# A change to a kernel

A Trainium2 kernel in raw Bass. Each change is traced through the code before it is run; then its result is given, and at the end why.

## The inputs

From the reference program:

~~~python
D_MODEL = 1024
BATCH = 1
SEQ = 1024
DEPTH = 1
DEC_BATCH = 1
DEC_SEQ = 256
PAST_LEN = 128
ATTN_WIDTH = D_MODEL // 2
RWKV_WIDTH = D_MODEL - ATTN_WIDTH
ATTN_HEADS = 4
ATTN_QK_DIM = ATTN_WIDTH // (2 * ATTN_HEADS)
ATTN_V_DIM = 2 * ATTN_QK_DIM
RWKV_HEAD = 64
RWKV_HEADS = RWKV_WIDTH // RWKV_HEAD
DECAY_LORA = 32
AAA_LORA = 32
GATE_LORA = 96
ATTN_COLS = 3 * ATTN_WIDTH
RWKV_COLS = 3 * RWKV_WIDTH + 2 * DECAY_LORA + 2 * AAA_LORA + GATE_LORA
IN_COLS = ATTN_COLS + RWKV_COLS
RWKV_SPLITS = tuple(int(s) for s in np.cumsum([RWKV_WIDTH] * 3 + [DECAY_LORA] * 2 + [AAA_LORA] * 2 + [GATE_LORA])[:-1])
N_EXPERTS = 16
EXPERT_FF = 2 * D_MODEL
CAPACITY_FACTOR = 2
Q_BLOCK = 128
NORM_EPS = 1e-6
GN_EPS = 64e-5
kernel_name = 'hybrid_diffattn_rwkv7_ec_encoder'
_drawn_inputs = setup_inputs
def setup_inputs(seed: int = 0) -> dict:
    key = jax.random.key(seed)
    ks = jax.random.split(key, 32)
    nrm = lambda i, shape, s: jax.random.normal(ks[i], shape, jnp.float32) * s
    L = DEPTH
    return {
        'x_prompt': nrm(0, (BATCH, SEQ, D_MODEL), 1.0),
        'x_sample': nrm(1, (DEC_BATCH, DEC_SEQ, D_MODEL), 1.0),
        'norm1_g': 1.0 + nrm(2, (L, D_MODEL), 0.02),
        'w_in': nrm(3, (L, D_MODEL, IN_COLS), D_MODEL ** -0.5),
        'lambda_qk': nrm(4, (L, 4, ATTN_QK_DIM), 0.1),
        'subln_g': 1.0 + nrm(5, (L, ATTN_V_DIM), 0.02),
        'shift_mu': jax.random.uniform(ks[6], (L, 2, RWKV_COLS), jnp.float32, 0.0, 0.5),
        'w0': jax.random.uniform(ks[7], (L, 2, RWKV_WIDTH), jnp.float32, -6.0, -0.5),
        'w2': nrm(8, (L, 2, DECAY_LORA, RWKV_WIDTH), 0.1 * DECAY_LORA ** -0.5),
        'a0': nrm(9, (L, 2, RWKV_WIDTH), 0.1),
        'a2': nrm(10, (L, 2, AAA_LORA, RWKV_WIDTH), 0.1 * AAA_LORA ** -0.5),
        'g2': nrm(11, (L, GATE_LORA, RWKV_WIDTH), GATE_LORA ** -0.5),
        'k_k': 0.85 + nrm(12, (L, RWKV_WIDTH), 0.02),
        'k_a': 1.0 + nrm(13, (L, RWKV_WIDTH), 0.02),
        'r_k': nrm(14, (L, RWKV_HEADS, RWKV_HEAD), 0.1),
        'lnx_w': 1.0 + nrm(15, (L, RWKV_WIDTH), 0.02),
        'lnx_b': nrm(16, (L, RWKV_WIDTH), 0.02),
        'w_out': nrm(17, (L, D_MODEL, D_MODEL), D_MODEL ** -0.5),
        'norm2_g': 1.0 + nrm(18, (L, D_MODEL), 0.02),
        'w_router': nrm(19, (L, D_MODEL, N_EXPERTS), D_MODEL ** -0.5),
        'w_gate': nrm(20, (L, N_EXPERTS, D_MODEL, EXPERT_FF), D_MODEL ** -0.5),
        'w_up': nrm(21, (L, N_EXPERTS, D_MODEL, EXPERT_FF), D_MODEL ** -0.5),
        'w_down': nrm(22, (L, N_EXPERTS, EXPERT_FF, D_MODEL), EXPERT_FF ** -0.5),
        'final_g': 1.0 + nrm(23, (D_MODEL,), 0.02),
    }
def setup_inputs(seed=0):
    import zlib
    import numpy as np
    out = dict(_drawn_inputs(seed))
    spreads = {}
    factors = {'lambda_qk': 5.417,
     'subln_g': 3.793,
     'w2': 8.0,
     'a0': 3.12,
     'a2': 3.612,
     'k_k': 5.205,
     'k_a': 4.886,
     'lnx_w': 4.621,
     'lnx_b': 7.245,
     'norm2_g': 4.31,
     'final_g': 2.903}
    for name, (base, spread) in spreads.items():
        noise = np.random.default_rng([zlib.crc32(name.encode()), seed]).standard_normal(out[name].shape)
        drawn = base * np.exp(spread * noise) if base else spread * noise
        out[name] = __import__('jax').numpy.asarray(drawn.astype(out[name].dtype))
    for name, factor in factors.items():
        out[name] = (out[name] * factor).astype(out[name].dtype)
    return out
~~~

## The kernel

This version passes the check below. Parts that the changes do not touch are left out, as marked.

~~~python
import math
from contextlib import ExitStack
import concourse.bass as bass
from concourse import mybir
import numpy as np
P = 128
D = 1024
KD = D // P
T0, T1 = 1024, 256
NT = T0 + T1
NTT = NT // P
HEADS_A = 4
AW = 512
RW = 512
RT = RW // P
LORA = 128
GATE = 96
IN_COLS = 3 * AW + 3 * RW + LORA + GATE
ZT = 3 * RT + 2
C = 64
NE = 16
# ... lines 22 to 28 left out
CHUNKS = ((0, 512), (512, 512), (1024, 256))
F_R, F_K, F_V, F_KK, F_SIG, F_IC, F_BONUS, F_GATE = 0, 4, 8, 12, 16, 24, 32, 36
N_FEAT = 40
P_MU = 0
P_W0 = P_MU + 2 * ZT
P_A0 = P_W0 + 2 * RT
P_KK = P_A0 + 2 * RT
P_KA = P_KK + RT
P_RK = P_KA + RT
P_LW = P_RK + RT
P_LB = P_LW + RT
N_PAR = P_LB + RT
BIAS_W = T0 + T0 - P
def build(nc, tokens, gains, sub_g, w_in, lam_qk, par, w2, a2, g2, w_out, w_router,
# ... lines 43 to 49 left out
    feat = nc.dram_tensor("feat", (N_FEAT, P, NT), F32).ap()
    resid = nc.dram_tensor("resid", (NT, D), F32).ap()
    h2 = nc.dram_tensor("h2", (NT, D), F32).ap()
    with ExitStack() as ctx:
        def sb(name, shape, dt=F32):
            return ctx.enter_context(nc.sbuf_tensor(name, shape, dt))
        ident = sb("ident", [P, P])
        onesbd = sb("onesbd", [P, P])
# ... lines 58 to 60 left out
        pars = sb("pars", [P, N_PAR])
        muc = sb("muc", [P, ZT])
        cst = sb("cst", [P, 4])
# ... lines 64 to 69 left out
        def at(off, *dims):
            n = int(np.prod(dims))
            v = arena[:, off:off + n]
            if len(dims) == 1:
                return v
            if len(dims) == 2:
                return v.rearrange("p (a b) -> p a b", b=dims[1])
            if len(dims) == 3:
                return v.rearrange("p (a b c) -> p a b c", b=dims[1], c=dims[2])
            return v.rearrange("p (a b c d) -> p a b c d", b=dims[1], c=dims[2], d=dims[3])
        F16 = mybir.dt.float16
        W_SCALE = 256.0
        Q_SCALE = 0.125
        PRODUCTS = ((0, 0), (0, 1), (1, 0))
        A_, B_, C_, D_ = 0, 10240, 20480, 25600
        E_ = D_ + ZT * NT
        hT2 = at(A_, KD * NT).bitcast(F16).rearrange("p (w k n) -> p w k n", w=2, k=KD)
        qk = at(B_, KD, NT)
        vt = at(C_, NTT, AW)
        zt = at(D_, ZT, NT)
        wraw = [at(B_ + (KD - 2 + b) * NT, KD * P) for b in range(2)]
# ... lines 91 to 97 stand in the diff
        g1 = at(D_ + 5 * D, D)
        wv = at(D_ + 8 * D, KD * AW)
        wv2 = at(D_ + 8 * D + KD * AW, KD * AW).bitcast(F16).rearrange("p (w m) -> p w m", w=2)
        assert D_ + 8 * D + 2 * KD * AW <= E_
        ps = ctx.enter_context(nc.psum_tensor("ps", [P, 8 * 512], F32))
        carry = sb("carry", [P, 4])
        def bank(b, n=512):
            return ps[:, b * 512:b * 512 + n]
        sems = {}
        def sem(name):
            sems[name] = ctx.enter_context(nc.semaphore(name))
            return sems[name]
        consts_in = sem("consts_in")
        tables_in = sem("tables_in")
        eps_ready = sem("eps_ready")
        x_in = [sem(f"x_in{b}") for b in range(2)]
# ... lines 114 to 130 left out
        with nc.Block() as block:
            @block.sync
            def _(sp):
                sp.dma_start(ident[:, :], c_mask[:, 0:P]).then_inc(consts_in, 16)
                sp.dma_start(g1, gains[0:1, :].partition_broadcast(P)).then_inc(consts_in, 16)
                for b in range(2):
                    sp.dma_start(xt[:, b], tokens[b * P:(b + 1) * P, :]).then_inc(x_in[b], 16)
                sp.dma_start(pars[:, :], par).then_inc(consts_in, 16)
                sp.dma_start(wv.rearrange("p (k n) -> p k n", n=AW), w_in[:, 2 * AW:3 * AW].rearrange("(k p) n -> p k n", p=P)).then_inc(wv_in, 16)
                with sp.Fori(1, NTT // 2) as j:
                    for b in range(2):
                        sp.wait_ge(x_free[b], j)
                        sp.dma_start(xt[:, b], tokens[ds((2 * j + b) * P, P), :]).then_inc(x_in[b], 16)
# ... lines 144 to 146 left out
                sp.dma_start(onesbd[:, :], c_mask[:, P:2 * P]).then_inc(tables_in, 16)
                sp.dma_start(subg[:, :], sub_g.partition_broadcast(P)).then_inc(tables_in, 16)
                sp.dma_start(causal[:, :, :].rearrange("p a b -> p (a b)"),
                             c_mask[:, 2 * P:2 * P + 4 * C]).then_inc(tables_in, 16)
                sp.dma_start(lvl[:, :, :, :].rearrange("p a b c -> p (a b c)"),
                             c_mask[:, 2 * P + 4 * C:2 * P + (4 + 2 * len(LEVELS)) * C]).then_inc(tables_in, 16)
                sp.dma_start(lamr[:, 0:256], lam_qk.partition_broadcast(P)).then_inc(tables_in, 16)
# ... lines 154 to 174 left out
            def _(act):
                act.wait_ge(eps_ready, 1)
                def pair(j):
                    for b in range(2):
# ... lines 179 to 181 left out
                        act.activation(small[:, 2 + b:3 + b], small[:, b:b + 1], ACT.Sqrt,
                                       bias=cst[:, 0:1], scale=1.0 / D).then_inc(rms_ready, 1)
# ... lines 184 to 195 left out
                def weights_hi(n, b):
                    act.wait_ge(w_in_in[b], 16 * n + 16)
                    act.activation(wb2[:, b, 0], wraw[b], ACT.Copy, scale=W_SCALE).then_inc(w_in_hi, 1)
# ... lines 199 to 216 left out
                def keep_qk(j, b, more):
# ... lines 218 to 220 left out
                    act.activation(qk[:, 2 * j + b, :], ps[:, b * 2048:b * 2048 + NT], ACT.Copy,
                                   scale=(Q_SCALE if 2 * j + b < HEADS_A else 1.0) / W_SCALE).then_inc(proj_out, 1)
# ... lines 223 to 226 left out
            def _(v):
# ... lines 228 to 253 left out
                def weights_lo(j, b):
                    v.wait_ge(w_in_hi, 2 * j + b + 2)
                    v.scalar_tensor_tensor(wb2[:, b, 1], wraw[b], W_SCALE, wb2[:, b, 0],
                                           ALU.mult, ALU.subtract).then_inc(w_in_split, 1)
# ... lines 258 to 270 left out
                with v.Fori(0, ZT // 2) as j:
                    for b in range(2):
# ... lines 273 to 278 left out
                        for step in range(3):
                            for o, c, n in ((1, 0, T0), (T0 + 2, T0, T1)):
                                dst = zt[:, ds(2 * j + b, 1), c:c + n].rearrange("p a b -> p (a b)")
                                if step == 0:
                                    v.tensor_scalar(dst, zpad[:, b, o:o + n], small[:, 8:9], None, ALU.mult)
                                else:
                                    src = zpad[:, b, o - 1:o - 1 + n] if step == 1 else zpad[:, b, o + 1:o + 1 + n]
# ... lines 286 to 294 left out
            def _(pe):
# ... lines 296 to 325 left out
                def project(b):
                    for o, c in CHUNKS:
                        for k in range(KD):
                            for n, (w, x) in enumerate(PRODUCTS):
# ... lines 330 to 334 left out
                    pe.wait_ge(w_in_split, b + 2)
                    project(b)
                with pe.Fori(1, ZT // 2 + 4) as j:
                    for b in range(2):
# ... lines 339 to 446 stand in the diff
                                    lamr[:, 128 * n + 64:128 * n + 128], ALU.mult)
# ... lines 448 to 485 stand in the diff
                v.tensor_scalar(cst[:, 2:3], small[:, 20:21], -LAMBDA_INIT, None, ALU.add)
        bias = [at(E_ + 2 * KD * P, BIAS_W)] + [at(A_ + 4096 + h * BIAS_W, BIAS_W) for h in range(HEADS_A - 1)]
        assert 4096 + (HEADS_A - 1) * BIAS_W <= B_ - A_
        bias_in = sem("bias_in")
        more_bias_in = sem("more_bias_in")
        sc = at(D_ + 2 * NT, 2, 2, T0)
        pd = at(D_ + 2 * NT + 4 * T0, 2, T0)
        pdT = at(D_ + 2 * NT + 6 * T0, 2, KD, P)
        oraw = at(D_ + 2 * NT + 8 * T0, HEADS_A, NTT, P)
        ojunk = at(A_ + 2048, P)
        ostat = at(A_ + 2048 + P, 3, HEADS_A * NTT)
        NR = 5
# ... lines 498 to 512 left out
        with nc.Block() as block:
# ... lines 514 to 568 left out
            def _(act):
                def probs(u):
                    n = units[u][2]
                    for m in range(2):
                        act.wait_ge(scores_read, 2 * u + m + 1)
                        act.activation(sc[:, u % 2, m, 0:n], sc[:, u % 2, m, 0:n], ACT.Exp,
                                       bias=srow[:, u % NR, m:m + 1],
# ... lines 576 to 598 left out
                act.activation(ostat[:, 1], ostat[:, 0], ACT.Sqrt, bias=cst[:, 0:1],
                               scale=1.0 / P).then_inc(act_small, 1)
# ... lines 601 to 649 left out
        yacc = at(B_ + RT * NT, RT, NT)
# ... lines 651 to 738 left out
        with nc.Block() as block:
# ... lines 740 to 900 left out
            def _(v):
                def items(x):
# ... lines 903 to 942 left out
                def step(g):
# ... lines 944 to 968 left out
                    for c in range(2):
# ... lines 970 to 975 left out
                        for d in range(2):
# ... lines 977 to 980 left out
                            first = tokens_of(g, d) + place(d, c) * C
# ... lines 982 to 1004 left out
                    v.drain().then_inc(state_ready[d], 1)
                    blocks(0, d)
                v.wait_ge(zeroed, 1)
                for g in range(NG):
# ... lines 1009 to 1016 stand in the diff
        o8 = D_ + (KD + 2) * D
        x6 = at(o8, 2, D)
        ot2 = at(o8 + 2 * D, 2 * KD * P).bitcast(F16).rearrange("p (b x k n) -> p b x k n", b=2, x=2, k=KD)
        h6 = at(o8 + 4 * D, 2, D)
        hT6 = at(o8 + 6 * D, 2, KD, P)
        o9 = o8 + 8 * D
        wr = at(o9, KD, NE)
        g2n = at(o9 + KD * NE, D)
        junk6 = at(o9 + KD * NE + D, D)
        logit = at(o9 + KD * NE + 2 * D, NTT, NE)
# ... lines 1027 to 1116 stand in the diff
        ring = [at(A_ + n * WCH, WCH) for n in range(RING)]
        ot_ready = sem("ot_ready")
        out_psum = sem("out_psum")
        x2_ready = sem("x2_ready")
# ... lines 1121 to 1140 left out
        with nc.Block() as block:
            @block.sync
            def _(sp):
# ... lines 1144 to 1151 left out
                with sp.Fori(0, NTT // 2 - 1) as j:
                    for b in range(2):
                        store(j, b)
                        sp.wait_ge(x2_stored[b], 16 * j + 16)
                        sp.dma_start(x6[:, b], tokens[ds((2 * j + b + 2) * P, P), :]).then_inc(x6_in[b], 16)
# ... lines 1157 to 1162 left out
            def _(pool):
                with pool.Fori(0, NTT // 2) as j:
                    for b in range(2):
                        pool.wait_ge(out_psum, 2 * j + b + 1)
                        src = qk[:, :, ds((2 * j + b) * P, P)]
                        pool.tensor_copy(ot2[:, b, 0], src)
                        pool.drain()
                        pool.tensor_tensor(ot2[:, b, 1], src, ot2[:, b, 0], ALU.subtract).then_inc(ot_ready, 1)
# ... lines 1171 to 1177 stand in the diff
                            ins = pe.matmul(bank(2 * b + half), ot2[:, b, x, k],
                                            wo2[:, k, w, half * 512:(half + 1) * 512],
                                            start=(k == 0 and n == 0), stop=(k == KD - 1 and n == 2))
                    return ins
                def turn(t, b):
                    pe.wait_ge(h6_ready, t + 1)
                    for k in range(KD):
                        o = (4 + k // 4) * 512 + (k % 4) * P
                        ins = pe.transpose(ps[:, o:o + P], h6[:, b, k * P:(k + 1) * P], ident[:, :])
# ... lines 1187 to 1209 left out
                for t in range(NTT):
                    if t >= 2:
                        pe.wait_ge(affT_read, t - 1)
                    pe.transpose(ps[0:NE, (t % 2) * 512:(t % 2) * 512 + P], logit[:, t], ident[:, :]).then_inc(affT_psum, 1)
            @block.scalar
            def _(act):
                act.drain().then_inc(logit_read, 1)
                def root(t, b):
                    act.wait_ge(x2_ready, t + 1)
                    act.activation(junk6, x6[:, b], ACT.Square, accum_out=small[:, b:b + 1])
                    act.drain()
                    act.activation(small[:, 2 + b:3 + b], small[:, b:b + 1], ACT.Sqrt,
                                   bias=cst[:, 0:1], scale=1.0 / D).then_inc(rms6_ready, 1)
                def keep(t, b):
# ... lines 1224 to 1227 left out
                    act.copy(logit[:, ds(t, 1)].rearrange("p a b -> p (a b)"),
                             bank(6, NE)).then_inc(logit_read, 1)
                root(0, 0)
                with act.Fori(0, NTT // 2 - 1) as j:
                    for b in range(2):
                        keep(j * 2 + b, b)
                        root(j * 2 + (b + 1), 1 - b)
                keep(NTT - 2, 0)
                root(NTT - 1, 1)
# ... lines 1237 to 1240 left out
                for t in range(NTT):
                    act.wait_ge(affT_psum, t + 1)
                    act.copy(aff[:, t * P:(t + 1) * P],
                             ps[0:NE, (t % 2) * 512:(t % 2) * 512 + P]).then_inc(affT_read, 1)
            @block.vector
# ... lines 1246 to 1252 stand in the diff
                        v.wait_ge(x6_in[b], 16 * j + 16)
                        v.scalar_tensor_tensor(x6[:, b], ps[:, b * 1024:(b + 1) * 1024], 1.0 / W_SCALE,
                                               x6[:, b], ALU.mult, ALU.add).then_inc(x2_ready, 1)
                        v.wait_ge(rms6_ready, 2 * j + b + 1)
                        v.reciprocal(small[:, 4 + b:5 + b], small[:, 2 + b:3 + b])
                        v.drain()
                        v.wait_ge(h6_stored[b], 16 * j + 16)
                        v.scalar_tensor_tensor(h6[:, b], x6[:, b], small[:, 4 + b:5 + b], g2n,
                                               ALU.mult, ALU.mult).then_inc(h6_ready, 1)
# ... lines 1262 to 1292 left out
        NFT = FF // P
# ... lines 1294 to 1323 left out
        with nc.Block() as block:
# ... lines 1325 to 1367 left out
            def _(pe):
# ... lines 1369 to 1399 left out
                def down(e):
                    pe.wait_ge(y_gated, e + 1)
                    for c in range(8):
# ... lines 1403 to 1413 left out
                        for f in range(2):
                            n = 2 * c + f
                            for i, (pw, px) in enumerate(PASSES):
                                first, last = n == 0 and i == 0, n == NFT - 1 and i == 2
# ... lines 1418 to 1479 left out
            def _(v):
                def lo(k, e, pieces):
                    for q in pieces:
                        v.wait_ge(w_hi, NP * NK * e + (NP * k + q + 1))
                        v.scalar_tensor_tensor(split[k % SPLIT][:, WCH + q * PW:WCH + (q + 1) * PW],
                                               ring[k % RING][:, q * PW:(q + 1) * PW], W_SCALE,
                                               split[k % SPLIT][:, q * PW:(q + 1) * PW],
                                               ALU.mult, ALU.subtract).then_inc(w_split, 1)
# ... lines 1488 to 1500 left out
                def expert(e, last):
# ... lines 1502 to 1505 left out
                    for n in range(NFT):
# ... lines 1507 to 1514 left out
                        v.tensor_tensor(hid2[:, 1, n], h32[:, n % 2], hid2[:, 0, n], ALU.subtract).then_inc(hid_ready, 1)
# ... lines 1516 to 1557 left out
                    lo(k, 0, range(NP))
                with again(v, 0, NE - 1) as e:
                    expert(e, False)
                expert(NE - 1, True)
# ... lines 1562 to 1568 stand in the diff
        with nc.Block() as block:
            @block.sync
# ... lines 1571 to 1579 stand in the diff
                sp.wait_ge(out_stored, 16 * NTT)
# ... lines 1581 to 1594 stand in the diff
                    v.drain()
                    v.scalar_tensor_tensor(xf[:, t], xf[:, t], small[:, 32 + t:33 + t], gf,
                                           ALU.mult, ALU.mult).then_inc(yf_ready, 1)
def masks():
# ... lines 1599 to 1603 left out
        before = row < col if d == 0 else row > col
        cols += [before, before | (row == col)]
    for d in range(2):
        for m in LEVELS:
            same = row // (2 * m) == col // (2 * m)
            first, second = (row, col) if d == 0 else (col, row)
# ... lines 1610 to 1645 left out
~~~

## The check

Each version is built for the chip and then run in the instruction-level simulator with its race detector on. The run must end, and the outputs must be finite and agree with the reference within bounds. A version can fail by a data race, a semaphore race, a deadlock, NaN or inf, wrong values, a read of memory that it has not written, or a refusal by the build. The simulator fills memory that was never written with NaN and refuses most reads of bytes that still belong to an earlier tile.

## Change 1, to the kernel above

~~~diff
--- before.py
+++ after.py
@@ -91,7 +91,7 @@
         wraw3 = [w.rearrange("p (k n) -> p k n", n=P) for w in wraw]
         wb2 = at(E_, 2 * KD * P).bitcast(F16).rearrange("p (b w m) -> p b w m", b=2, w=2)
         zpad = at(E_ + 2 * KD * P, 2, NT + 3)
-        loraw = at(E_, 4 * RW)
+        loraw = at(E_, RW)
         xt = at(D_, 2, D)
         hb = at(D_ + 2 * D, 2, D)
         junk = at(D_ + 4 * D, D)
@@ -339,108 +339,176 @@
                         pe.wait_ge(w_in_split, 2 * j + b + 2)
                         pe.wait_ge(proj_out, 2 * j + b - 1)
                         project(b)
-        sq = at(A_, 2, NT)
-        oba = at(A_ + 2 * NT, 2, NT)
+        sqk = at(A_, 2, NT)
+        rk = at(A_ + 2 * NT, 2, NT)
         obv = at(A_ + 4 * NT, 2, NT)
-        tmp = at(A_ + 6 * NT, 2, NT)
+        oba = [at(E_ + 2 * KD * P, 4, 512), at(A_ + 6 * NT, 4, 512)]
+        krs = at(A_ + 6 * NT + 4 * 512, RT, NTT, 2)
+        assert 6 * NT + 4 * 512 + RT * NTT * 2 <= B_ - A_
         lora_in = sem("lora_in")
-        loraw_zero = sem("loraw_zero")
         tanh_done = sem("tanh_done")
-        sq_ready = sem("sq_ready")
-        pre_psum = sem("pre_psum")
-        root_ready = sem("root_ready")
-        pset_read = sem("pset_read")
-        oba_full = sem("oba_full")
-        obv_full = sem("obv_full")
+        squared = sem("squared")
+        var_psum = sem("var_psum")
+        std_ready = sem("std_ready")
+        rstd_ready = sem("rstd_ready")
+        rk_ready = sem("rk_ready")
+        lora_psum = sem("lora_psum")
+        lora_read = sem("lora_read")
+        chunk_psum = sem("chunk_psum")
+        chunk_read = sem("chunk_read")
         oba_stored = [sem(f"oba_stored{b}") for b in range(2)]
         obv_stored = [sem(f"obv_stored{b}") for b in range(2)]
         act_small = sem("act_small")
         lam_dot = sem("lam_dot")
-        items = []
-        for f in range(RT):
-            items.append(("kk", f, 0, F_KK + f))
-            for d in range(2):
-                items.append(("sig", f, d, F_SIG + RT * d + f))
-                items.append(("ic", f, d, F_IC + RT * d + f))
-                if d == 0:
-                    items.append(("bonus", f, 0, F_BONUS + f))
-            items.append(("gate", f, 0, F_GATE + f))
-        sums = [n for n in range(len(items)) if items[n][0] in ("kk", "bonus")]
-        acts = [n for n in range(len(items)) if n not in sums]
-        n_sums = [sum(1 for x in items[:n] if x[0] in ("kk", "bonus")) for n in range(len(items) + 1)]
         Z_LORA, Z_GATE = 3 * RT, 3 * RT + 1
+        JOBS = (("gate", 0), ("gate", 1), ("kk", 0), ("bonus", 0), ("kk", 1), ("bonus", 1),
+                ("kk", 2), ("bonus", 2), ("gate", 2), ("kk", 3), ("bonus", 3), ("gate", 3))
+        F_OF = {"kk": F_KK, "bonus": F_BONUS, "gate": F_GATE}
+        LORA = [(f, o, c) for f in range(RT) for o, c in CHUNKS]
+        JB = 4
         with nc.Block() as block:
             @block.sync
             def _(sp):
-                sp.wait_ge(loraw_zero, 1)
                 for n, w in enumerate((w2[0], w2[1], a2[0], a2[1])):
-                    sp.dma_start(loraw[32 * n:32 * n + 32, RW * n:RW * (n + 1)], w).then_inc(lora_in, 16)
+                    sp.dma_start(loraw[32 * n:32 * n + 32, :], w).then_inc(lora_in, 16)
                 sp.dma_start(g2s[:, :], g2).then_inc(lora_in, 16)
-                for a, n in enumerate(acts):
-                    sp.wait_ge(oba_full, a + 1)
-                    sp.dma_start(feat[items[n][3]], oba[:, a % 2]).then_inc(oba_stored[a % 2], 16)
+                for g, (f, o, c) in enumerate(LORA):
+                    sp.wait_ge(lora_read, 4 * g + 4)
+                    sp.dma_start(feat[F_SIG + f:F_SIG + f + 3 * RT + 1:RT, :, o:o + c].rearrange("t p n -> p t n"),
+                                 oba[g % 2][:, :, 0:c]).then_inc(oba_stored[g % 2], 16)
                 for b in range(2):
-                    sp.wait_ge(oba_stored[b], 16 * len(acts[b::2]))
+                    sp.wait_ge(oba_stored[b], 16 * (len(LORA) // 2))
             @block.gpsimd
             def _(pool):
-                for s, n in enumerate(sums):
-                    pool.wait_ge(obv_full, s + 1)
-                    pool.dma_start(feat[items[n][3]], obv[:, s % 2]).then_inc(obv_stored[s % 2], 16)
+                for q, (what, f) in enumerate(JOBS):
+                    pool.wait_ge(chunk_read, 3 * q + 3)
+                    pool.dma_start(feat[F_OF[what] + f], obv[:, q % 2]).then_inc(obv_stored[q % 2], 16)
                 for b in range(2):
-                    pool.wait_ge(obv_stored[b], 16 * len(sums[b::2]))
+                    pool.wait_ge(obv_stored[b], 16 * (len(JOBS) // 2))
                 pool.wait_ge(z_stored, 16)
             @block.tensor
             def _(pe):
+                head_col = onesbd[:, :].rearrange("p (a b) -> p a b", b=C)[:, :, 0]
                 pe.wait_ge(tables_in, 5 * 16)
-                for n, (what, f, d, _) in enumerate(items):
-                    if what in ("kk", "bonus"):
-                        pe.wait_ge(sq_ready, n_sums[n + 1])
-                    if n >= 2:
-                        pe.wait_ge(pset_read, n - 1)
-                    if n == acts[0]:
+                def lora(g):
+                    f, o, c = LORA[g]
+                    if g == 0:
                         pe.wait_ge(tanh_done, 1)
                         pe.wait_ge(lora_in, 5 * 16)
-                    for o, c in CHUNKS:
-                        dst = ps[:, (n % 2) * 2048 + o:(n % 2) * 2048 + o + c]
-                        if what in ("kk", "bonus"):
-                            ins = pe.matmul(dst, onesbd[:, :], sq[:, n_sums[n] % 2, o:o + c], start=True, stop=True)
-                        elif what == "gate":
+                    for n in range(4):
+                        if g:
+                            pe.wait_ge(lora_read, 4 * g + n - 3)
+                        pe.matmul(bank(n, c), loraw[32 * n:32 * n + 32, f * P:(f + 1) * P],
+                                  zt[32 * n:32 * n + 32, Z_LORA, o:o + c], start=True, stop=True
+                                  ).then_inc(lora_psum, 1)
+                def head_sums(f):
+                    pe.wait_ge(squared, f + 1)
+                    for t in range(NTT):
+                        o = 7 * 512 + 2 * (NTT * f + t)
+                        ins = pe.matmul(ps[:, o:o + 2], sqk[:, f % 2, t * P:(t + 1) * P], head_col,
+                                        start=True, stop=True)
+                    ins.then_inc(var_psum, 1)
+                def job(q):
+                    what, f = JOBS[q]
+                    if what == "kk":
+                        pe.wait_ge(rstd_ready, f + 1)
+                    elif what == "bonus":
+                        pe.wait_ge(rk_ready, f + 1)
+                    for n, (o, c) in enumerate(CHUNKS):
+                        if q:
+                            pe.wait_ge(chunk_read, 3 * q + n - 2)
+                        dst = ps[:, JB * 512 + o:JB * 512 + o + c]
+                        if what == "gate":
                             ins = pe.matmul(dst, g2s[:, f * P:(f + 1) * P], zt[0:GATE, Z_GATE, o:o + c],
                                             start=True, stop=True)
+                        elif what == "bonus":
+                            ins = pe.matmul(dst, onesbd[:, :], rk[:, f % 2, o:o + c], start=True, stop=True)
                         else:
-                            w = (d if what == "sig" else 2 + d) * RW + f * P
-                            ins = pe.matmul(dst, loraw[:, w:w + P], zt[:, Z_LORA, o:o + c], start=True, stop=True)
-                    ins.then_inc(pre_psum, 1)
+                            for t in range(o // P, (o + c) // P):
+                                for h in range(2):
+                                    x = JB * 512 + t * P
+                                    ins = pe.matmul(ps[C * h:C * h + C, x:x + P],
+                                                    krs[:, f, t, h:h + 1].broadcast_to([P, C]),
+                                                    ident[:, :], start=True, stop=True)
+                        ins.then_inc(chunk_psum, 1)
+                lora(0)
+                head_sums(0)
+                lora(1)
+                head_sums(1)
+                lora(2)
+                job(0)
+                lora(3)
+                head_sums(2)
+                lora(4)
+                job(1)
+                head_sums(3)
+                lora(5)
+                lora(6)
+                for q in range(2, len(JOBS)):
+                    job(q)
+                    if q + 5 < len(LORA):
+                        lora(q + 5)
             @block.scalar
             def _(act):
                 act.activation(zt[0:64, Z_LORA, :], zt[0:64, Z_LORA, :], ACT.Tanh)
                 act.activation(zt[0:GATE, Z_GATE, :], zt[0:GATE, Z_GATE, :], ACT.Sigmoid).then_inc(tanh_done, 1)
+                def sigmoids(g):
+                    f, o, c = LORA[g]
+                    if g >= 2:
+                        act.wait_ge(oba_stored[g % 2], 16 * (g // 2))
+                    for n, first in enumerate((P_W0, P_W0 + RT, P_A0, P_A0 + RT)):
+                        act.wait_ge(lora_psum, 4 * g + n + 1)
+                        act.activation(oba[g % 2][:, n, 0:c], bank(n, c), ACT.Sigmoid,
+                                       bias=pars[:, first + f:first + f + 1]).then_inc(lora_read, 1)
+                for g in range(5):
+                    sigmoids(g)
+                for f in range(RT):
+                    act.wait_ge(var_psum, f + 1)
+                    act.activation(krs[:, f].rearrange("p a b -> p (a b)"),
+                                   ps[:, 7 * 512 + 2 * NTT * f:7 * 512 + 2 * NTT * (f + 1)],
+                                   ACT.Sqrt).then_inc(std_ready, 1)
+                for g in range(5, len(LORA)):
+                    sigmoids(g)
                 act.wait_ge(lam_dot, 1)
                 act.activation(small[:, 18:20], small[:, 16:18], ACT.Exp).then_inc(act_small, 1)
-                for n, (what, f, d, _) in enumerate(items):
-                    src = ps[:, (n % 2) * 2048:(n % 2) * 2048 + NT]
-                    act.wait_ge(pre_psum, n + 1)
-                    if what in ("kk", "bonus"):
-                        i = n_sums[n]
-                        if i >= 2:
-                            act.wait_ge(obv_full, i - 1)
-                        act.activation(tmp[:, i % 2], src, ACT.Sqrt if what == "kk" else ACT.Copy)
-                        act.drain().then_inc(root_ready, 1)
-                    else:
-                        a = n - n_sums[n]
-                        if a >= 2:
-                            act.wait_ge(oba_stored[a % 2], 16 * (a // 2))
-                        if what == "gate":
-                            act.copy(oba[:, a % 2], src)
-                        else:
-                            first = P_W0 if what == "sig" else P_A0
-                            act.activation(oba[:, a % 2], src, ACT.Sigmoid,
-                                           bias=pars[:, first + RT * d + f:first + RT * d + f + 1])
-                        act.drain().then_inc(oba_full, 1)
-                    act.drain().then_inc(pset_read, 1)
             @block.vector
             def _(v):
-                v.memset(loraw, 0.0).then_inc(loraw_zero, 1)
+                def square(f):
+                    dst = sqk[:, f % 2]
+                    if f >= 2:
+                        v.wait_ge(var_psum, f - 1)
+                    v.tensor_scalar(dst, zt[:, RT + f], pars[:, P_KK + f:P_KK + f + 1], None, ALU.mult)
+                    v.drain()
+                    v.tensor_tensor(dst, dst, dst, ALU.mult).then_inc(squared, 1)
+                def weighted(f):
+                    if f >= 2:
+                        v.wait_ge(chunk_psum, 3 * JOBS.index(("bonus", f - 2)) + 3)
+                    v.scalar_tensor_tensor(rk[:, f % 2], zt[:, f], pars[:, P_RK + f:P_RK + f + 1], zt[:, RT + f],
+                                           ALU.mult, ALU.mult).then_inc(rk_ready, 1)
+                def invert(f):
+                    x = krs[:, f].rearrange("p a b -> p (a b)")
+                    v.wait_ge(std_ready, f + 1)
+                    v.tensor_scalar(x, x, 1e-12, None, ALU.max)
+                    v.drain()
+                    v.reciprocal(x, x).then_inc(rstd_ready, 1)
+                def job(q):
+                    what, f = JOBS[q]
+                    if q >= 2:
+                        v.wait_ge(obv_stored[q % 2], 16 * (q // 2))
+                    for n, (o, c) in enumerate(CHUNKS):
+                        v.wait_ge(chunk_psum, 3 * q + n + 1)
+                        dst, src = obv[:, q % 2, o:o + c], ps[:, JB * 512 + o:JB * 512 + o + c]
+                        if what == "gate":
+                            ins = v.tensor_copy(dst, src)
+                        elif what == "bonus":
+                            ins = v.tensor_tensor(dst, src, zt[:, 2 * RT + f, o:o + c], ALU.mult)
+                        else:
+                            ins = v.scalar_tensor_tensor(dst, zt[:, RT + f, o:o + c], pars[:, P_KK + f:P_KK + f + 1],
+                                                         src, ALU.mult, ALU.mult)
+                        ins.then_inc(chunk_read, 1)
+                square(0)
+                square(1)
+                weighted(0)
                 v.wait_ge(tables_in, 5 * 16)
                 for n in range(2):
                     v.tensor_tensor(lamr[:, 256 + 64 * n:320 + 64 * n], lamr[:, 128 * n:128 * n + 64],
@@ -448,38 +516,18 @@
                 v.drain()
                 v.tensor_reduce(small[:, 16:18], lamr[:, 256:384].rearrange("p (a b) -> p a b", b=64),
                                 AX, ALU.add).then_inc(lam_dot, 1)
-                def operand(n):
-                    what, f, _, _ = items[n]
-                    if n_sums[n] >= 2:
-                        last = [m for m in range(n) if items[m][0] in ("kk", "bonus")][-2]
-                        v.wait_ge(pre_psum, last + 1)
-                    dst = sq[:, n_sums[n] % 2]
-                    if what == "kk":
-                        v.tensor_scalar(dst, zt[:, RT + f], pars[:, P_KK + f:P_KK + f + 1], None, ALU.mult)
-                        v.drain()
-                        v.tensor_tensor(dst, dst, dst, ALU.mult).then_inc(sq_ready, 1)
-                    else:
-                        v.scalar_tensor_tensor(dst, zt[:, f], pars[:, P_RK + f:P_RK + f + 1], zt[:, RT + f],
-                                               ALU.mult, ALU.mult).then_inc(sq_ready, 1)
-                operand(sums[0])
-                for s, n in enumerate(sums):
-                    if s + 1 < len(sums):
-                        operand(sums[s + 1])
-                    what, f, _, _ = items[n]
-                    v.wait_ge(root_ready, s + 1)
-                    if what == "kk":
-                        v.tensor_scalar(tmp[:, s % 2], tmp[:, s % 2], 1e-12, None, ALU.max)
-                        v.drain()
-                        v.reciprocal(tmp[:, s % 2], tmp[:, s % 2])
-                        v.drain()
-                    if s >= 2:
-                        v.wait_ge(obv_stored[s % 2], 16 * (s // 2))
-                    if what == "kk":
-                        v.scalar_tensor_tensor(obv[:, s % 2], zt[:, RT + f], pars[:, P_KK + f:P_KK + f + 1],
-                                               tmp[:, s % 2], ALU.mult, ALU.mult)
-                    else:
-                        v.tensor_tensor(obv[:, s % 2], tmp[:, s % 2], zt[:, 2 * RT + f], ALU.mult)
-                    v.drain().then_inc(obv_full, 1)
+                square(2)
+                square(3)
+                job(0)
+                weighted(1)
+                job(1)
+                for f in range(RT):
+                    invert(f)
+                for q in range(2, len(JOBS)):
+                    job(q)
+                    what, f = JOBS[q]
+                    if what == "bonus" and f + 2 < RT:
+                        weighted(f + 2)
                 v.wait_ge(act_small, 1)
                 v.tensor_tensor(small[:, 20:21], small[:, 19:20], small[:, 18:19], ALU.subtract)
                 v.drain()
@@ -1009,8 +1057,8 @@
                     step(g)
         bonus = at(A_, RT, NT)
         gate = at(R2, RT, NT)
-        cen = at(A_ + RT * NT, 2, NT)
-        csq = at(A_ + (RT + 2) * NT, 2, NT)
+        csq = at(A_ + RT * NT, 2, NT)
+        rstd = at(A_ + (RT + 2) * NT, 2, NTT, 2)
         wo_raw = at(D_ + 2 * D, KD, D)
         assert KD == 2 * RT
         wo2 = at(D_, KD * D).bitcast(F16).rearrange("p (k w n) -> p k w n", k=KD, w=2)
@@ -1027,90 +1075,130 @@
         lstat = at(o9 + KD * NE + 2 * D + NTT * NE, 2, NTT)
         aff = at(o9 + KD * NE + 2 * D + NTT * NE + 2 * NTT, NT)[0:NE]
         assert o9 + KD * NE + 2 * D + NTT * NE + 2 * NTT + NT <= E_ + 2 * KD * P + 2 * (NT + 3)
-        inv_s = at(o9 + KD * NE + D, 2, NT)
-        assert o9 + KD * NE + D + 2 * NT <= E_ + 2 * KD * P + 2 * (NT + 3)
         post_in = sem("post_in")
-        wo_in = sem("wo_in")
+        wo_in = [sem(f"wo_in{b}") for b in range(2)]
         wo_hi = sem("wo_hi")
         wo_lo = sem("wo_lo")
         x6_in = [sem(f"x6_in{b}") for b in range(2)]
         normed_ready = sem("normed_ready")
         sum_psum = sem("sum_psum")
         centred = sem("centred")
-        var_psum = sem("var_psum")
-        std_ready = sem("std_ready")
-        post_done = sem("post_done")
+        rstd_psum = sem("rstd_psum")
         with nc.Block() as block:
             @block.sync
             def _(sp):
                 sp.dma_start(bonus, feat[F_BONUS:F_BONUS + RT].rearrange("t p n -> p t n")).then_inc(post_in, 16)
                 sp.dma_start(gate, feat[F_GATE:F_GATE + RT].rearrange("t p n -> p t n")).then_inc(post_in, 16)
-                sp.dma_start(wo_raw, w_out.rearrange("(k p) n -> p k n", p=P)).then_inc(wo_in, 16)
-                sp.dma_start(wr, w_router.rearrange("(k p) n -> p k n", p=P)).then_inc(wo_in, 16)
-                sp.dma_start(g2n, gains[1:2, :].partition_broadcast(P)).then_inc(wo_in, 16)
+                for b in range(2):
+                    sp.dma_start(wo_raw[:, RT * b:RT * b + RT], w_out[RT * b * P:(RT * b + RT) * P]
+                                 .rearrange("(k p) n -> p k n", p=P)).then_inc(wo_in[b], 16)
                 for b in range(2):
                     sp.dma_start(x6[:, b], tokens[b * P:(b + 1) * P, :]).then_inc(x6_in[b], 16)
+                sp.dma_start(g2n, gains[1:2, :].partition_broadcast(P)).then_inc(tables_in, 16)
+                sp.dma_start(wr, w_router.rearrange("(k p) n -> p k n", p=P)).then_inc(tables_in, 16)
             @block.gpsimd
             def _(pool):
                 pool.wait_ge(post_in, 32)
-                for f in range(RT):
-                    for k in (2 * f, 2 * f + 1):
-                        pool.wait_ge(wo_hi, k + 1)
-                        pool.tensor_tensor(wo2[:, k, 1], wo_raw[:, k], wo2[:, k, 0], ALU.subtract).then_inc(wo_lo, 1)
+                for f in range(RT - 1):
                     pool.wait_ge(normed_ready, f + 1)
-                    pool.tensor_tensor(yacc[:, f], cen[:, f % 2], gate[:, f], ALU.mult).then_inc(post_done, 1)
+                    pool.tensor_tensor(yacc[:, f], yacc[:, f], gate[:, f], ALU.mult)
             @block.tensor
             def _(pe):
-                def head_sum(b, src):
-                    for o, c in CHUNKS:
-                        ins = pe.matmul(ps[:, b * 2048 + o:b * 2048 + o + c], onesbd[:, :], src[:, o:o + c],
-                                        start=True, stop=True)
-                    return ins
-                for f in range(RT):
+                head_col = onesbd[:, :].rearrange("p (a b) -> p a b", b=C)[:, :, 0]
+                def head_sum(f):
                     if f:
                         pe.wait_ge(centred, f)
-                    head_sum(0, yacc[:, f]).then_inc(sum_psum, 1)
-                    pe.wait_ge(std_ready, 2 * f + 1)
-                    head_sum(1, csq[:, f % 2]).then_inc(var_psum, 1)
+                    for o, c in CHUNKS:
+                        ins = pe.matmul(ps[:, o:o + c], onesbd[:, :], yacc[:, f, o:o + c], start=True, stop=True)
+                    ins.then_inc(sum_psum, 1)
+                def token_var(f):
+                    pe.wait_ge(squared, RT + f + 1)
+                    for t in range(NTT):
+                        o = (3 + 4 * (f % 2)) * 512 + 2 * t
+                        ins = pe.matmul(ps[:, o:o + 2], csq[:, f % 2, t * P:(t + 1) * P], head_col,
+                                        start=True, stop=True)
+                    ins.then_inc(var_psum, 1)
+                def spread(f):
+                    pe.wait_ge(rstd_ready, RT + f + 1)
+                    if f:
+                        pe.wait_ge(normed_ready, f)
+                    for t in range(NTT):
+                        for h in range(2):
+                            ins = pe.matmul(ps[C * h:C * h + C, 2048 + t * P:2048 + (t + 1) * P],
+                                            rstd[:, f % 2, t, h:h + 1].broadcast_to([P, C]),
+                                            ident[:, :], start=True, stop=True)
+                    ins.then_inc(rstd_psum, 1)
+                head_sum(0)
+                head_sum(1)
+                token_var(0)
+                for f in range(RT):
+                    if f + 2 < RT:
+                        head_sum(f + 2)
+                    spread(f)
+                    if f + 1 < RT:
+                        token_var(f + 1)
             @block.scalar
             def _(act):
-                for f in range(RT):
+                def square(f):
                     act.wait_ge(centred, f + 1)
-                    act.activation(csq[:, f % 2], cen[:, f % 2], ACT.Square).then_inc(std_ready, 1)
-                    act.wait_ge(var_psum, f + 1)
+                    act.activation(csq[:, f % 2], yacc[:, f], ACT.Square).then_inc(squared, 1)
+                def root(f):
+                    act.wait_ge(var_psum, RT + f + 1)
                     if f >= 2:
-                        act.wait_ge(normed_ready, f - 1)
-                    act.activation(inv_s[:, f % 2], ps[:, 2048:2048 + NT], ACT.Sqrt, bias=cst[:, 1:2],
-                                   scale=1.0 / 64).then_inc(std_ready, 1)
-                    if f == 0:
-                        act.wait_ge(wo_in, 48)
-                    for k in (2 * f, 2 * f + 1):
-                        act.activation(wo_raw[:, k], wo_raw[:, k], ACT.Copy, scale=W_SCALE)
-                        act.drain()
+                        act.wait_ge(rstd_psum, f - 1)
+                    act.activation(rstd[:, f % 2].rearrange("p a b -> p (a b)"),
+                                   bank(3 + 4 * (f % 2), 2 * NTT), ACT.Sqrt, bias=cst[:, 1:2],
+                                   scale=1.0 / C).then_inc(std_ready, 1)
+                def weights_hi(b):
+                    act.wait_ge(wo_in[b], 16)
+                    for k in range(RT * b, RT * b + RT):
                         if k >= 2:
                             act.wait_ge(wo_lo, k - 1)
-                        act.copy(wo2[:, k, 0], wo_raw[:, k]).then_inc(wo_hi, 1)
+                        act.activation(wo2[:, k, 0], wo_raw[:, k], ACT.Copy, scale=W_SCALE).then_inc(wo_hi, 1)
+                square(0)
+                for f in range(RT):
+                    if f + 1 < RT:
+                        square(f + 1)
+                    root(f)
+                    if f >= 2:
+                        weights_hi(f - 2)
             @block.vector
             def _(v):
                 def centre(f):
                     v.wait_ge(sum_psum, f + 1)
+                    v.scalar_tensor_tensor(yacc[:, f], ps[:, 0:NT], -1.0 / C, yacc[:, f],
+                                           ALU.mult, ALU.add).then_inc(centred, 1)
+                def invert(f):
+                    v.wait_ge(std_ready, RT + f + 1)
+                    x = rstd[:, f % 2].rearrange("p a b -> p (a b)")
+                    v.reciprocal(x, x).then_inc(rstd_ready, 1)
+                def normed(f):
+                    y = yacc[:, f]
+                    v.wait_ge(rstd_psum, f + 1)
+                    v.scalar_tensor_tensor(y, y, pars[:, P_LW + f:P_LW + f + 1], ps[:, 2048:2048 + NT],
+                                           ALU.mult, ALU.mult)
+                    v.drain()
+                    if f == 0:
+                        v.wait_ge(post_in, 32)
+                    v.scalar_tensor_tensor(y, y, pars[:, P_LB + f:P_LB + f + 1], bonus[:, f],
+                                           ALU.add, ALU.add).then_inc(normed_ready, 1)
+                def weights_lo(b):
+                    for k in range(RT * b, RT * b + RT):
+                        v.wait_ge(wo_hi, k + 1)
+                        v.scalar_tensor_tensor(wo2[:, k, 1], wo_raw[:, k], W_SCALE, wo2[:, k, 0],
+                                               ALU.mult, ALU.subtract).then_inc(wo_lo, 1)
+                centre(0)
+                centre(1)
+                for f in range(RT):
+                    invert(f)
+                    if f + 2 < RT:
+                        centre(f + 2)
+                    normed(f)
+                    if f == RT - 1:
+                        v.drain()
+                        v.tensor_tensor(yacc[:, f], yacc[:, f], gate[:, f], ALU.mult)
                     if f >= 2:
-                        v.wait_ge(post_done, f - 1)
-                    v.scalar_tensor_tensor(cen[:, f % 2], ps[:, 0:NT], -1.0 / 64, yacc[:, f],
-                                           ALU.mult, ALU.add).then_inc(centred, 1)
-                centre(0)
-                v.wait_ge(post_in, 32)
-                for f in range(RT):
-                    if f + 1 < RT:
-                        centre(f + 1)
-                    v.wait_ge(std_ready, 2 * f + 2)
-                    v.reciprocal(inv_s[:, f % 2], inv_s[:, f % 2])
-                    v.drain()
-                    v.scalar_tensor_tensor(cen[:, f % 2], cen[:, f % 2], pars[:, P_LW + f:P_LW + f + 1],
-                                           inv_s[:, f % 2], ALU.mult, ALU.mult)
-                    v.drain()
-                    v.scalar_tensor_tensor(cen[:, f % 2], cen[:, f % 2], pars[:, P_LB + f:P_LB + f + 1],
-                                           bonus[:, f], ALU.add, ALU.add).then_inc(normed_ready, 1)
+                        weights_lo(f - 2)
         RING = 6
         AHEAD = 5
         WCH = 2048
@@ -1171,7 +1259,7 @@
             @block.tensor
             def _(pe):
                 pe.drain().then_inc(out_psum, 2)
-                pe.wait_ge(wo_in, 48)
+                pe.wait_ge(tables_in, 7 * 16)
                 def project(t, b, half):
                     for k in range(KD):
                         for n, (x, w) in enumerate(PRODUCTS):
@@ -1246,7 +1334,7 @@
             def _(v):
                 for b in range(2):
                     v.drain().then_inc(h6_stored[b], 16)
-                v.wait_ge(wo_in, 48)
+                v.wait_ge(tables_in, 7 * 16)
                 with v.Fori(0, NTT // 2) as j:
                     for b in range(2):
                         v.wait_ge(out_psum, 2 * j + b + 3)
@@ -1562,7 +1650,9 @@
         xf = at(A_, NTT, D)
         gf = at(D_ + 4 * D, D)
         jf = at(D_ + 5 * D, D)
-        xf_in = [sem(f"xf_in{b}") for b in range(NTT // 2)]
+        xf_in = sem("xf_in")
+        XF = [(x_in[0], 16 * (NTT // 2)), (x_in[1], 16 * (NTT // 2)), (x6_in[0], 16 * (NTT // 2)),
+              (x6_in[1], 16 * (NTT // 2)), (xf_in, 0)]
         rmsf = sem("rmsf")
         yf_ready = sem("yf_ready")
         out_stored = sem("out_stored")
@@ -1571,9 +1661,9 @@
             def _(sp):
                 for b in range(NTT // 2):
                     sp.dma_start(xf[:, 2 * b:2 * b + 2], resid[2 * b * P:(2 * b + 2) * P, :]
-                                 .rearrange("(t p) n -> p t n", p=P)).then_inc(xf_in[b], 16)
+                                 .rearrange("(t p) n -> p t n", p=P)).then_inc(XF[b][0], 16)
                     if b == 0:
-                        sp.dma_start(gf, gains[2:3, :].partition_broadcast(P)).then_inc(xf_in[0], 16)
+                        sp.dma_start(gf, gains[2:3, :].partition_broadcast(P)).then_inc(tables_in, 16)
                 for t in range(NTT):
                     sp.wait_ge(yf_ready, t + 1)
                     sp.dma_start(out[t * P:(t + 1) * P, :], xf[:, t]).then_inc(out_stored, 16)
@@ -1581,14 +1671,14 @@
             @block.scalar
             def _(act):
                 for t in range(NTT):
-                    act.wait_ge(xf_in[t // 2], 32 if t < 2 else 16)
+                    act.wait_ge(XF[t // 2][0], XF[t // 2][1] + 16)
                     act.activation(jf, xf[:, t], ACT.Square, accum_out=small[:, t:t + 1])
                     act.drain()
                     act.activation(small[:, 16 + t:17 + t], small[:, t:t + 1], ACT.Sqrt,
                                    bias=cst[:, 0:1], scale=1.0 / D).then_inc(rmsf, 1)
             @block.vector
             def _(v):
-                v.wait_ge(xf_in[0], 32)
+                v.wait_ge(tables_in, 8 * 16)
                 for t in range(NTT):
                     v.wait_ge(rmsf, t + 1)
                     v.reciprocal(small[:, 32 + t:33 + t], small[:, 16 + t:17 + t])
~~~

### Trace

1. Hunks in order.
 - `loraw` shrinks to 512 columns at E_.
 - Feature phase: new `sqk`, `rk`, `oba[0..1]`, `krs`; PSUM banks 0-3 (`lora`), 4-6 (`job`), 7 (`head_sums`); semaphores `squared`, `var_psum`, `std_ready`, `rstd_ready`, `rk_ready`, `lora_*`, `chunk_*`.
 - Post phase: centring in place in `yacc`; `rstd` at A_+(RT+2)*NT; banks 0-2, 3/7, 4-6; `wo_in` split in two; `wo_lo` moves to the vector engine; `g2n` and `wr` count on `tables_in`.
 - Out-projection waits become `tables_in` 112.
 - Final norm reuses `x_in` and `x6_in`, with `tables_in` 128 for `gf`.

2. Space. `krs` ends at 7680+2048+80 = 9808, under 10240. `oba[0]` takes 2048 columns at E_+2048, inside the old `zpad` (2566). `loraw` ends at E_+512. `csq` ends at A_+7680 and `rstd` adds 40. All fit.

3. Does `loraw` without its memset read unwritten bytes? `loraw[32*n:32*n+32, f*P:(f+1)*P]` reads only rows loaded by DMA n, after `lora_in` 80. The row start 96 with K=32 is a legal tile position in the Trainium skill. The four row tiles write four different banks, `bank(n, c)`, so different row tiles do not share a bank within a call.

4. Lora ring. `lora(1)` n=0 waits `lora_read` 1 and n=3 waits 4; `lora(11)` n=3 waits 44. Each bank is read before rewrite. ACT writes `oba[g % 2]` only after `oba_stored` 16*(g//2): g=2 needs 16, g=11 needs 80. The DMA slice for f=3 starts at 19 and stops at 32, giving 19, 23, 27, 31, matching sig 0/1 and ic 0/1. The order of `P_W0, P_W0 + RT, P_A0, P_A0 + RT` agrees.

5. Jobs. Chunk n of job q waits `chunk_read` 3q+n-2, so q=1, n=0 needs 1 and q=11, n=2 needs 33. DVE reads bank 4+n after `chunk_psum` 3q+n+1. `rk` slot reuse: `weighted(2)` waits 12, the end of job 3; `weighted(3)` waits 18, the end of job 5. `obv` waits 16*(q//2). Each closes on its own line.

6. The broadcast in "kk": stationary `krs[:, f, t, h:h+1]` repeated 64 times against `ident` gives out[m, n] = krs[n], the token's factor on 64 partitions. `head_col` selects columns 0 and 64 of `onesbd`, so the two sums are per head. Values agree with the old 64-row sum.

7. Deadlock in the feature phase? PE order is lora0, hs0, lora1, hs1, lora2, job0, lora3, hs2, lora4, job1, hs3, lora5, lora6, job2. ACT runs `sigmoids` 0-4, four square roots, then sigmoids 5. The fourth root needs `var_psum` 4 from hs3, which needs `squared` 4; `square(3)` needs `var_psum` 2. `lora(5)` needs `lora_read` 17-20 (sigmoids 4), and `lora(6)` needs 21-24 (sigmoids 5), after the roots. Job 2 needs `rstd_ready` 1, available after the first root. No cycle.

8. Bank 7: can ACT read it while PE writes it? All four `head_sums` write `o = 7 * 512 + 2 * (NTT * f + t)`, columns 0-79 of one bank over all 128 partitions. Root f reads columns 20f to 20f+19 after only `act.wait_ge(var_psum, f + 1)`.
 For root 0, ACT has passed sigmoids 4, hence `lora_psum` 20, hence lora4 complete. PE order puts hs0, hs1 and hs2 before that, so those are finished.
 hs3 lies after lora4 and job1. It waits on `squared` 4; job1 before it waits on `chunk_read` 1-3 from DVE job 0. Neither waits on a root. Root 0 waits on `var_psum` 1, long satisfied, and roots 1 and 2 on 2 and 3. So roots 0-2 and hs3 have no order in either direction; only root 3 follows hs3.

9. Does the timing keep them apart? After lora4, PE has the three gate matmuls of job1 and then hs3's ten matmuls; ACT has the four sigmoids of group 4 (also waiting for the store of group 2) and then the roots. These are stretches of the same order, and the sigmoid-to-sqrt table switch also shifts ACT. The bytes differ (columns 0-59 against 60-79), but the Trainium skill states that a TensorE write and a ScalarE read in one bank and quadrant collide even at disjoint columns, and that hardware does not arbitrate. No printed line closes this.

10. Post phase. `head_sum(f)` waits `centred` f before reusing banks 0-2. `token_var` alternates banks 3 and 7; `token_var(2)` follows `squared` 7, which ACT issues after root 0, and `spread(1)`. `spread(f)` waits `normed_ready` f. `rstd` reuse waits `rstd_psum` f-1; `csq` reuse by `square(2)` follows root 0. Counts start at RT=4 from the earlier phase, so RT+f+1 is right. `y` has a drain between its two updates.

11. `wo2[k]` overlays `wo_raw[k-2]`. ACT waits `wo_lo` k-1 for k>=2, so raw k-2 is spent. `weights_hi(0)` on ACT follows root 2 and pairs with `weights_lo(0)` after `normed(2)`, with no cycle. The lo part is raw*256 - hi, as required. The last gate multiply on DVE follows a drain and the earlier `post_in` wait.

12. Reused counters. `x_in[b]` totals 16+4*16 = 80, `x6_in[b]` also 80, so the waits of 96 each need the new load. `tables_in` is 80, then 112, then 128. Increments are separated by blocks.

13. Ranking. Values, counters, space and progress close. What remains is the unordered bank-7 access: hs3's PE writes beside ACT roots 0-2, in the feature phase. The forecast is a PSUM bank conflict, with the reservation that the columns are disjoint and a byte-based check, or a lucky interleaving, would let it through.

Verdict before the run: it fails with a data race (chance of passing: 42 in 100).

### Result

The version failed with a data race.

~~~text
PsumBankConflict: PSUM bank conflict (core 0): Activation READ(ps) and the earlier PE WRITE(ps) both use PSUM bank 7, partitions 0-31, and nothing orders them: the earlier instruction is PE instruction #1966 and engine Activation is only synchronized with PE instructions through #1957.
Prior Instruction I-1408 :  PE Matmult out=[dt.float32@ps_set+3654:[[4096, 128], [1, 2]]] in=[dt.float32@onesbd_set:[[128, 128], [64, 2]], dt.float32@arena_set+1920:[[48140, 128], [1, 128]]] start_tensor_calc=True stop_tensor_calc=True tile_size=(128, 128) tile_position=(0, 0) 
Current Instruction I-1653 : ACT Activation wait:S[var_psum]>=1 out=[dt.float32@arena_set+9728:[[48140, 128], [1, 20]]] in=[dt.float32@ps_set+3584:[[4096, 128], [1, 20]], 0, 1, 0] func=ActivationFunctionType.Sqrt  update:S[std_ready]++1
~~~

## Trying a fix

Step 8 found this fault. The PE write at `ps` column 3654 is 7*512+70, so f=3 and t=5 of `head_sums(3)`; the ACT read at 3584 is root 0, released by `var_psum` 1. Every root has to wait for all four `head_sums`, count `RT`.

~~~diff
--- before.py
+++ after.py
@@ -464,5 +464,5 @@
                     sigmoids(g)
                 for f in range(RT):
-                    act.wait_ge(var_psum, f + 1)
+                    act.wait_ge(var_psum, RT)
                     act.activation(krs[:, f].rearrange("p a b -> p (a b)"),
                                    ps[:, 7 * 512 + 2 * NTT * f:7 * 512 + 2 * NTT * (f + 1)],
~~~

At `var_psum` 4 every write of bank 7 in this block is complete before root 0 reads it. The wait adds no cycle: `head_sums(3)` needs `squared` 4, job 0's chunks and sigmoids up to group 3, none of which needs a root. In the next block banks 3 and 7 are reused only after their roots through `spread`. The remaining risk is a second fault in the later phases or left-out lines that the first one hid. Chance of passing: 84 in 100.

The patched version passed the check.

The run confirms that waiting for `var_psum` 4 removes the bank 7 conflict and that no deadlock follows. The patched version was not run on a chip. The patch cures the fault; it gives up the freedom of roots 0-2 to run before `head_sums(3)`. Another place is the order in `pe`: with `head_sums(3)` ahead of `lora(4)`, the `lora_psum` waits of `sigmoids(4)` would cover it (not run), so the roots do not themselves have to wait for count `RT`, as the try put it. The block with `spread` is also not the next one, as the try called it: other blocks stand between it and the feature phase, and most of their lines are left out. No hunk was tested alone.

## Why change 1 failed

The deciding rule is in the Trainium skill's page on PSUM: a TensorE write and a ScalarE read in one bank and quadrant collide even at disjoint columns, without arbitration. Before the change the items took turns on two sets of banks: ACT read a set after `pre_psum`, and PE rewrote it only after `pset_read`. On hardware, by the same page, an overlap of the two raises `PSUM_COLLISION` and the read mostly returns wrong data (not run).

The trace in hindsight. The forecast was right, and step 8 decided it: roots 0-2 and `head_sums(3)` have no order in either direction. The result settles step 13's reservation about "a byte-based check": columns that do not overlap were still refused, by bank. Step 9's timing comparison was a guess and was not needed. The first run stopped in the feature phase and tested none of the later closings; the patched version, changed in one wait, ran through all phases and passed, which agrees with the closings on values, counters, space and progress.

To carry over. When a change packs several TensorE results into one PSUM bank and reads them piece by piece, check that each read waits for, or is otherwise ordered with, every matmul into that bank and quadrant, including later ones at other columns. The same holds for accesses of any two of TensorE, ScalarE and VectorE to one bank and quadrant.
